# A change to a kernel

A Trainium2 kernel in Tile for eight cores. Each change is traced through the code before it is run; then its result is given, and at the end why.

## The inputs

From the reference program:

~~~python
D_MODEL = 1024
BATCH = 1
SEQ = 512
DEPTH = 2
GRID_W = 64
CTX_LEN = 256
MIX_WIDTH = D_MODEL
RET_WIDTH = MIX_WIDTH // 2
RET_HEADS = 8
RET_HEAD_DIM = RET_WIDTH // RET_HEADS
FOURIER_WIDTH = MIX_WIDTH // 4
FOURIER_GROUPS = 4
CONV_WIDTH = MIX_WIDTH // 4
CONV_GROUPS = 4
CHUNK = 128
ROPE_BASE = 10000.0
FFN_HIDDEN = ((8 * D_MODEL // 3 + 127) // 128) * 128
EPS = 1e-6
Q0 = 0
K0 = Q0 + RET_WIDTH
V0 = K0 + RET_WIDTH
G0 = V0 + RET_WIDTH
F0 = G0 + RET_WIDTH
CB0 = F0 + FOURIER_WIDTH
CC0 = CB0 + CONV_WIDTH
CH0 = CC0 + CONV_WIDTH
IN_WIDTH = CH0 + CONV_WIDTH
kernel_name = 'hybrid_retention_fourier_shortconv_dit'
_drawn_inputs = setup_float32
def setup_float32(seed: int = 0) -> dict:
    key = jax.random.key(0)
    ks = jax.random.split(key, 14)
    f32 = jnp.float32
    def nrm(k, shape, scale):
        return jax.random.normal(k, shape, f32) * scale
    base = np.log(2.0 ** (5.0 + np.arange(RET_HEADS)) - 1.0).astype(np.float32)
    return {
        'x': nrm(ks[0], (BATCH, SEQ, D_MODEL), 1.0),
        'c': nrm(ks[1], (BATCH, D_MODEL), 1.0),
        'ctx': nrm(ks[2], (BATCH, CTX_LEN, D_MODEL), 1.0),
        'c_ctx': nrm(ks[3], (D_MODEL,), 1.0),
        'w_mod': nrm(ks[4], (DEPTH, D_MODEL, 6 * D_MODEL), D_MODEL ** -0.5),
        'b_mod': nrm(ks[5], (DEPTH, 6 * D_MODEL), 0.02),
        'w_in': nrm(ks[6], (DEPTH, D_MODEL, IN_WIDTH), D_MODEL ** -0.5),
        'ret_decay_logit': jnp.asarray(base) + nrm(ks[7], (DEPTH, 2, RET_HEADS), 0.1),
        'mix_conv_w': nrm(ks[8], (DEPTH, 3, CONV_WIDTH), 3 ** -0.5),
        'w_out': nrm(ks[9], (DEPTH, MIX_WIDTH, D_MODEL), MIX_WIDTH ** -0.5),
        'ffn_w_up': nrm(ks[10], (DEPTH, D_MODEL, 2 * FFN_HIDDEN), D_MODEL ** -0.5),
        'ffn_conv_w': nrm(ks[11], (DEPTH, 3, 2 * FFN_HIDDEN), 3 ** -0.5),
        'ffn_w_down': nrm(ks[12], (DEPTH, FFN_HIDDEN, D_MODEL), FFN_HIDDEN ** -0.5),
        'final_norm_g': 1.0 + nrm(ks[13], (D_MODEL,), 0.05),
    }
def setup_float32(seed=0):
    import zlib
    import numpy as np
    out = dict(_drawn_inputs(seed))
    spreads = {}
    factors = {}
    for name, (base, spread) in spreads.items():
        noise = np.random.default_rng([zlib.crc32(name.encode()), seed]).standard_normal(out[name].shape)
        drawn = base * np.exp(spread * noise) if base else spread * noise
        out[name] = __import__('jax').numpy.asarray(drawn.astype(out[name].dtype))
    for name, factor in factors.items():
        out[name] = (out[name] * factor).astype(out[name].dtype)
    return out
def setup_inputs():
    return {k: jnp.asarray(v).astype(jnp.bfloat16) for k, v in setup_float32(0).items()}
~~~

## The kernel

This version passes the check below.

~~~python
import numpy as np
import ml_dtypes
import concourse.bass as bass
from concourse import mybir
F32 = mybir.dt.float32
BF = mybir.dt.bfloat16
ALU = mybir.AluOpType
ACTF = mybir.ActivationFunctionType
AXES = ("core_a", "core_b", "hbm")
GROUPS = [list(range(8))]
EPS = 1e-6
HP = 352
PS = (128, 128, 96)
def input_shard_spec():
    return {
        "c": (None, AXES),
        "c_ctx": (AXES,),
        "w_mod": (None, AXES, None),
        "ret_decay_logit": (None, None, AXES),
        "mix_conv_w": (None, None, AXES),
        "ffn_w_down": (None, AXES, None),
    }
def _bf(a):
    return np.ascontiguousarray(a.astype(ml_dtypes.bfloat16))
def _tables():
    tau = np.arange(256)[:, None].astype(np.float64)
    s = np.arange(256)[None, :].astype(np.float64)
    ae = 2 * np.pi * tau * (2 * s) / 512
    ao = 2 * np.pi * tau * (2 * s + 1) / 512
    dft = np.stack([np.cos(ae), -np.sin(ae), np.cos(ao), -np.sin(ao)], axis=1)
    dft = dft.reshape(2, 128, 4, 256).transpose(1, 0, 2, 3)
    c = np.arange(64)[:, None].astype(np.float64)
    ch = np.zeros((8, 64, 64))
    for r in range(8):
        cp = (r % 2) * 32 + np.arange(32)[None, :]
        ch[r, :, :32] = np.cos(2 * np.pi * c * cp / 64) / 8
        ch[r, :, 32:] = np.sin(2 * np.pi * c * cp / 64) / 8
    t = np.arange(512)
    freq = 10000.0 ** (-np.arange(16) / 16.0)
    ang = np.concatenate([(t // 64)[:, None] * freq, (t % 64)[:, None] * freq], axis=1).T
    cos = np.tile(np.cos(ang), (4, 1))
    sin = np.concatenate([-np.sin(ang), np.sin(ang)] * 2, axis=0)
    rope = np.stack([cos, sin], axis=1)
    perm = np.zeros((128, 128))
    for m in range(128):
        b, d = divmod(m, 64)
        perm[b * 64 + (d + 32) % 64, m] = 1.0
    misc = np.concatenate([np.eye(128), perm], axis=1)
    return _bf(dft), _bf(ch), _bf(rope), _bf(misc)
def kernel(tc, ins, outs):
    nc = tc.nc
    out = outs[0]
    dft_np, ch_np, rope_np, misc_np = _tables()
    dft_d = nc.inline_tensor(dft_np, name="dft_tab")
    ch_d = nc.inline_tensor(ch_np, name="ch_tab")
    rope_d = nc.inline_tensor(rope_np, name="rope_tab")
    misc_d = nc.inline_tensor(misc_np, name="misc_tab")
    pid = nc.sync.partition_id()
    import contextlib
    from concourse.mybir import EngineType as ET
    with contextlib.ExitStack() as es:
        es.enter_context(tc.manual_schedule(engines={ET.PE, ET.DVE, ET.Activation, ET.SP}))
        W = es.enter_context(tc.sbuf_pool(name="w", bufs=1))
        X = es.enter_context(tc.sbuf_pool(name="xch", bufs=1))
        T = es.enter_context(tc.sbuf_pool(name="tmp", bufs=2))
        PM = es.enter_context(tc.psum_pool(name="pm", bufs=4))
        PA = es.enter_context(tc.psum_pool(name="pa", bufs=2))
        PT = es.enter_context(tc.psum_pool(name="pt", bufs=1))
        PJ = es.enter_context(tc.psum_pool(name="pj", bufs=1))
        dma = nc.sync.dma_start
        V = nc.vector
        misc = W.tile([128, 256], BF, name="misc")
        cc_raw = W.tile([128, 2], BF, name="cc_raw")
        xnat = W.tile([128, 1024], BF, name="xnat")
        wmc = {}
        def load_wm(l, c):
            t = X.tile([128, 2048], BF, name=f"wm{l}{c}", tag="wm", bufs=3)
            dma(out=t[:], in_=ins["w_mod"][l, :, c * 2048:(c + 1) * 2048])
            wmc[l, c] = t
        brow = W.tile([96, 128], BF, name="brow")
        dl = W.tile([128, 4], BF, name="dl")
        cwrow = W.tile([6, 2, HP], BF, name="cwrow")
        grow = W.tile([8, 128], BF, name="grow")
        mcw = W.tile([128, 6], BF, name="mcw")
        rope = W.tile([128, 2, 512], BF, name="rope")
        dft = W.tile([128, 2, 4, 256], BF, name="dft")
        chd = W.tile([64, 64], BF, name="chd")
        wi = [W.tile([128, 8, 224], BF, name=f"wi{l}") for l in range(2)]
        wv = [W.tile([128, 8, 192], BF, name=f"wv{l}") for l in range(2)]
        wf = [W.tile([128, 8, 64], BF, name=f"wf{l}") for l in range(2)]
        wo = [W.tile([128, 1024], BF, name=f"wo{l}") for l in range(2)]
        wu = [W.tile([128, 8, 2, HP], BF, name=f"wu{l}") for l in range(2)]
        wd = [W.tile([128, 3, 1024], BF, name=f"wd{l}") for l in range(2)]
        def load_wi(l):
            src = ins["w_in"][l].rearrange("(k p) n -> p k n", p=128)
            dma(out=wf[l][:], in_=src[:, :, bass.ds((pid // 2) * 64 + 2048, 64)])
            for (w_, o, n, base) in ((wi, 0, 64, 0), (wi, 64, 64, 512), (wv, 0, 64, 1024), (wv, 128, 64, 1536)):
                dma(out=w_[l][:, :, o:o + n], in_=src[:, :, bass.ds(pid * 64 + base, n)])
            for (o, base) in ((192, 2304), (128, 2560), (160, 2816)):
                dma(out=wi[l][:, :, o:o + 32], in_=src[:, :, bass.ds(pid * 32 + base, 32)])
        def load_wo(l):
            dma(out=wo[l][0:64, :], in_=ins["w_out"][l, bass.ds(pid * 64, 64), :])
            dma(out=wo[l][96:128, :], in_=ins["w_out"][l, bass.ds(pid * 32 + 512, 32), :])
            dma(out=wo[l][64:96, :], in_=ins["w_out"][l, bass.ds(pid * 32 + 768, 32), :])
        def load_ffn(l):
            src = ins["ffn_w_up"][l].rearrange("(k p) n -> p k n", p=128)
            for k in range(0, 8, 4):
                dma(out=wu[l][:, k:k + 4, 0, :], in_=src[:, k:k + 4, bass.ds(pid * HP, HP)])
                dma(out=wu[l][:, k:k + 4, 1, :], in_=src[:, k:k + 4, bass.ds(pid * HP + 2816, HP)])
            for k in range(3):
                dma(out=wd[l][:PS[k], k, :], in_=ins["ffn_w_down"][l, 128 * k:128 * k + PS[k], :])
        nc.scalar.dma_start(out=cc_raw[:, 0:1], in_=ins["c"].rearrange("o p -> p o"))
        nc.scalar.dma_start(out=cc_raw[:, 1:2], in_=ins["c_ctx"].rearrange("(p o) -> p o", o=1))
        dma(out=xnat[0:32, :], in_=ins["ctx"][0, bass.ds(pid * 32, 32), :])
        dma(out=xnat[32:64, :], in_=ins["x"][0, bass.ds(pid * 32, 32), :])
        dma(out=xnat[64:96, :], in_=ins["x"][0, bass.ds(pid * 32 + 256, 32), :])
        load_wm(0, 0)
        dma(out=misc[:], in_=misc_d[:, :])
        dma(out=brow[:], in_=ins["b_mod"].rearrange("l (t c) -> (l t) c", c=128))
        dma(out=dl[:], in_=ins["ret_decay_logit"].rearrange("l d o -> o (l d)").broadcast_to([128, 4]))
        dma(out=chd[:], in_=ch_d[bass.ds(pid, 1), :, :].rearrange("o a b -> (o a) b"))
        load_wi(0)
        dma(out=mcw[0:32, :], in_=ins["mix_conv_w"].rearrange("l t c -> c (l t)"))
        ident = misc[:, 0:128]
        perm = misc[:, 128:256]
        def ag(dst, src, pat, stream):
            with tc.collective(replica_groups=GROUPS, shared_outs=[dst], sems=1, stream=stream) as cc:
                (r,) = cc.sems
                inc = cc.remote_dma_broadcast_einops(dst, src, remote_sem=r, repeat=pat)
                cc.wait_inc(r, inc, acquire=[dst])
        def ag2(dst, src, stream):
            with tc.collective(replica_groups=GROUPS, shared_outs=[dst[:]], sems=1, stream=stream) as cc:
                (r,) = cc.sems
                inc = cc.remote_dma_broadcast_einops(dst[:], src, remote_sem=r, repeat="R (p f) c -> S (R p) f c",
                                                     sizes={"f": 2})
                cc.wait_inc(r, inc, acquire=[dst[:]])
        def a2a(dst, src, stream):
            with tc.collective(replica_groups=GROUPS, shared_outs=[dst], sems=1, stream=stream) as cc:
                (r,) = cc.sems
                inc = cc.remote_dma_broadcast_einops(dst, src, remote_sem=r, rearrange="R p S f -> S p R f")
                cc.wait_inc(r, inc, acquire=[dst])
        BN = "CAB"
        I32 = mybir.dt.int32
        C0, C1, C2 = 0.63541677, -0.04858394, 0.00166861
        SV = float(np.sqrt(C2 * 2.0 ** -64))
        QA = C1 * 2.0 ** -64 / SV
        QB = C0 * 2.0 ** -64
        def neg_rsqrt(src, n, rows=128):
            xe = T.tile([rows, n], F32, name="rq_x", tag=f"rq_x{n}")
            t = T.tile([rows, n], F32, name="rq_t", tag=f"rq_t{n}")
            w = T.tile([rows, n], F32, name="rq_w", tag=f"rq_w{n}")
            r = T.tile([rows, n], F32, name="rq_r", tag=f"rq_r{n}", bufs=3)
            V.tensor_scalar(out=xe[:], in0=src, scalar1=EPS, scalar2=None, op0=ALU.add)
            V.tensor_scalar(out=t[:].bitcast(I32), in0=xe[:].bitcast(I32), scalar1=1, scalar2=-1,
                            op0=ALU.logical_shift_right, op1=ALU.bitwise_xor)
            V.scalar_tensor_tensor(out=w[:], in0=t[:], scalar=2.0 ** -64, in1=t[:], op0=ALU.mult, op1=ALU.mult)
            V.scalar_tensor_tensor(out=w[:], in0=w[:], scalar=SV * 2.0 ** -64, in1=xe[:], op0=ALU.mult, op1=ALU.mult)
            V.scalar_tensor_tensor(out=w[:], in0=w[:], scalar=QA, in1=w[:], op0=ALU.add, op1=ALU.mult)
            V.scalar_tensor_tensor(out=r[:], in0=w[:], scalar=QB, in1=t[:], op0=ALU.add, op1=ALU.mult)
            return r
        ones = W.tile([128, 128], BF, name="ones")
        V.memset(ones[:], 1.0 / 1024)
        lnb = W.tile([128, 1], F32, name="lnb")
        V.memset(lnb[:], float(np.log(0.125)))
        warm_ = W.tile([128, 512], BF, name="warm")
        V.memset(warm_[:], 0.0)
        dmy = W.tile([128, 1], F32, name="dmy")
        nc.scalar.activation(dmy[:], lnb[:], ACTF.Silu)
        cs = W.tile([128, 2], BF, name="cs")
        nc.scalar.activation(cs[:], cc_raw[:], ACTF.Silu)
        pj = PJ.tile([128, 512], F32, name="pj")
        def warm(n):
            for _ in range(n):
                nc.tensor.matmul(pj[:], lhsT=warm_[:, 0:128], rhs=warm_[:], start=True, stop=True)
        nb = W.tile([128, 96], F32, name="nb")
        mod = [W.tile([128, 48, 2], F32, name=f"mod{l}") for l in range(2)]
        mrc = {}
        def mods_send(l, t0, t1, stream):
            n = t1 - t0
            pm_ = PT.tile([128, n, 2], F32, name="pmod", tag="pt")
            for j in range(n):
                nc.tensor.matmul(pm_[:, j, :], lhsT=wmc[l, (t0 + j) // 16][:, ((t0 + j) % 16) * 128:((t0 + j) % 16 + 1) * 128],
                                 rhs=cs[:], start=True, stop=True)
            snd = X.tile([128, n * 2], F32, name=f"ms{l}_{t0}")
            rcv = X.tile([128, 8, n * 2], F32, name=f"mr{n}", tag="mr")
            V.tensor_copy(snd[:], pm_[:].rearrange("p a b -> p (a b)"))
            ag(rcv[:], snd[:], "R p f -> S p R f", stream)
            mrc[l, t0] = rcv
        def mods_recv(l, t0, t1):
            n = t1 - t0
            m = mod[l][:, t0:t1, :]
            V.tensor_reduce(out=m.rearrange("p a b -> p (a b)"), in_=mrc[l, t0][:].rearrange("p r f -> p f r"),
                            axis=mybir.AxisListType.X, op=ALU.add)
            V.tensor_tensor(out=m, in0=nb[:, l * 48 + t0:l * 48 + t1].unsqueeze(2).to_broadcast([128, n, 2]), in1=m,
                            op=ALU.subtract)
        sqn = T.tile([96, 1024], F32, name="sqn", bufs=1)
        msn = T.tile([96, 1], F32, name="msn", bufs=1)
        nc.scalar.activation(sqn[:], xnat[0:96, :], ACTF.Square, scale=1.0 / 32, accum_out=msn[:])
        rn = neg_rsqrt(msn[:], 1, 96)
        xh = T.tile([96, 1024], BF, name="xh", bufs=1)
        V.tensor_scalar(out=xh[:], in0=xnat[0:96, :], scalar1=rn[:], scalar2=None, op0=ALU.mult)
        mods_send(0, 0, 16, "M")
        def bt(ap):
            return ap.unsqueeze(2).to_broadcast([128, 8, 32])
        def bk(ap):
            return ap.unsqueeze(1).to_broadcast([128, 8, 32])
        ptx = PM.tile([128, 8, 96], BF, name="ptx", tag="mm")
        for k in range(8):
            nc.tensor.transpose(ptx[:, k, :], xh[:, k * 128:(k + 1) * 128], ident[0:96, 0:96])
        xg = []
        for b in range(3):
            hs = X.tile([128, 8, 32], BF, name=f"hs{b}")
            if b == 1:
                nc.scalar.copy(hs[:], ptx[:, :, 32 * b:32 * b + 32])
            else:
                V.tensor_copy(hs[:], ptx[:, :, 32 * b:32 * b + 32])
            hb = X.tile([128, 8, 8, 32], BF, name=f"h{b}")
            ag(hb[:], hs[:], "R p a b -> S p R a b", BN[b])
            xg.append(hb)
        xall = W.tile([128, 3, 8, 32], F32, name="xall")
        xr = [xall[:, b] for b in range(3)]
        def load_xr():
            p = PM.tile([128, 8, 96], BF, name="ptr", tag="mm")
            for k in range(8):
                nc.tensor.transpose(p[:, k, :], xnat[0:96, k * 128:(k + 1) * 128], ident[0:96, 0:96])
            V.tensor_copy(xall[:].rearrange("p b k t -> p k b t"), p[:].rearrange("p k (b t) -> p k b t", b=3))
        z = W.tile([128, 4], F32, name="dz")
        za = W.tile([128, 4], F32, name="dza")
        ld = W.tile([128, 4], F32, name="ld")
        V.tensor_scalar(out=z[:], in0=dl[:], scalar1=0.0, scalar2=None, op0=ALU.min)
        V.scalar_tensor_tensor(out=za[:], in0=z[:], scalar=2.0, in1=dl[:], op0=ALU.mult, op1=ALU.subtract)
        nc.scalar.activation(za[:], za[:], ACTF.Exp)
        nc.scalar.activation(za[:], za[:], ACTF.Ln, bias=1.0)
        V.tensor_tensor(out=ld[:], in0=z[:], in1=za[:], op=ALU.subtract)
        nl = W.tile([128, 4], F32, name="nl")
        V.tensor_scalar(out=nl[:], in0=ld[:], scalar1=-1.0, scalar2=None, op0=ALU.mult)
        eb_ = W.tile([128, 4], F32, name="eb_")
        for l in range(2):
            V.tensor_scalar(out=eb_[:, 2 * l:2 * l + 1], in0=ld[:, 2 * l:2 * l + 1], scalar1=512.0, scalar2=lnb[:],
                            op0=ALU.mult, op1=ALU.add)
            V.tensor_scalar(out=eb_[:, 2 * l + 1:2 * l + 2], in0=ld[:, 2 * l + 1:2 * l + 2], scalar1=256.0,
                            scalar2=lnb[:], op0=ALU.mult, op1=ALU.add)
        pb = PT.tile([128, 96], BF, name="pb", tag="pt")
        nc.tensor.transpose(pb[:], brow[:], ident[0:96, 0:96])
        V.tensor_scalar(out=nb[:], in0=pb[:], scalar1=-1.0, scalar2=None, op0=ALU.mult)
        nbv = nb[:].rearrange("p (l s t) -> p l s t", l=2, s=6)
        for s_ in (1, 4):
            V.tensor_scalar(out=nbv[:, :, s_, :], in0=nbv[:, :, s_, :], scalar1=-1.0, scalar2=None, op0=ALU.add)
        NU = 896
        dif = X.tile([128, NU], F32, name="dif", tag="wm", bufs=3)
        nc.gpsimd.iota(dif[:], pattern=[[1, NU]], base=-384, channel_multiplier=-1,
                       allow_small_or_imprecise_dtypes=True)
        Gm = [W.tile([128, NU], BF, name=f"G{l}") for l in range(2)]
        Gc = [W.tile([128, 640], BF, name=f"Gc{l}") for l in range(2)]
        def mask_act(l):
            lf, nlb = ld[:, 2 * l:2 * l + 1], nl[:, 2 * l + 1:2 * l + 2]
            a = X.tile([128, NU], F32, name="ma", tag="wm", bufs=3)
            e1 = X.tile([128, 640], F32, name="e1")
            e2 = X.tile([128, 640], F32, name="e2")
            nc.scalar.activation(a[:], dif[:], ACTF.Copy, scale=lf)
            nc.scalar.activation(e1[:], dif[:, 0:640], ACTF.Exp, bias=eb_[:, 2 * l:2 * l + 1], scale=lf)
            nc.scalar.activation(e2[:], dif[:, 0:640], ACTF.Exp, bias=eb_[:, 2 * l + 1:2 * l + 2], scale=nlb)
            return a, e1, e2
        def mask_min(l, m):
            V.scalar_tensor_tensor(out=m[0][:], in0=dif[:], scalar=nl[:, 2 * l + 1:2 * l + 2], in1=m[0][:],
                                   op0=ALU.mult, op1=ALU.min)
            nc.scalar.activation(Gm[l][:], m[0][:], ACTF.Exp, bias=lnb[:])
        def mask_fin(l, m):
            V.tensor_tensor(out=Gc[l][:], in0=m[1][:], in1=m[2][:], op=ALU.add)
            V.scalar_tensor_tensor(out=Gm[l][:, 384:512], in0=ident, scalar=0.125, in1=Gm[l][:, 384:512],
                                   op0=ALU.mult, op1=ALU.add)
        mk0 = mask_act(0)
        def prep_wi(l):
            wfT = T.tile([64, 8, 128], BF, name="wfT", bufs=1)
            p1 = PM.tile([64, 8, 128], BF, name="pwf", tag="mm")
            for k in range(8):
                nc.tensor.transpose(p1[:, k, :], wf[l][:, k, :], ident)
            V.tensor_copy(wfT[:, 0:4], p1[:, 0:4])
            nc.scalar.copy(wfT[:, 4:8], p1[:, 4:8])
            p2 = PM.tile([128, 8, 64], F32, name="mm", tag="mm")
            for k in range(8):
                nc.tensor.matmul(p2[:, k, :], lhsT=wfT[:, k, :], rhs=chd[:], start=True, stop=True)
            V.tensor_copy(wv[l][:, :, 64:128], p2[:])
        hbuf = {}
        def modulate(b):
            s = 0 if b > 0 else 1
            hm = X.tile([128, 8, 256], BF, name=f"hm{b}", tag=f"rc{b}")
            for k in range(8):
                V.tensor_scalar(out=hm[:, k, :].rearrange("p (r t) -> p r t", r=8), in0=xg[b][:, :, k, :],
                                scalar1=mod[0][:, 8 + k, s:s + 1], scalar2=mod[0][:, k, s:s + 1],
                                op0=ALU.mult, op1=ALU.subtract)
            hbuf[b] = hm[:].rearrange("p k t -> p k t")
        def gate(ap):
            V.memset(ap, 0.0)
        def loads0():
            gate(rope[0:1, 0, 0:1])
            dma(out=rope[:], in_=rope_d[:, :, :])
            dma(out=dft[:], in_=dft_d[:, :, :, :])
            load_wo(0)
            load_wm(0, 1)
            load_wm(0, 2)
            cwsrc = ins["ffn_conv_w"].rearrange("l t c -> (l t) c")
            dma(out=cwrow[:, 0, :], in_=cwsrc[:, bass.ds(pid * HP, HP)])
            dma(out=cwrow[:, 1, :], in_=cwsrc[:, bass.ds(pid * HP + 2816, HP)])
            load_ffn(0)
        mcwf = W.tile([128, 6], F32, name="mcwf")
        dg = W.tile([128, 6, 32], BF, name="dg")
        nc.gpsimd.tensor_copy(mcwf[0:32, :], mcw[0:32, :])
        for j in range(6):
            nc.gpsimd.tensor_scalar(out=dg[0:32, j, :], in0=ident[0:32, 0:32], scalar1=mcwf[0:32, j:j + 1],
                                    scalar2=None, op0=ALU.mult)
        rbuf, upre = {}, {}
        def red(b, mod_sc=None):
            s = 0 if b > 0 else 1
            ps = PA.tile([128, 8, 32], F32, name="psum_r", tag="pa")
            rc = rbuf[b]
            for r in range(8):
                nc.tensor.matmul(ps[:].rearrange("p a b -> p (a b)"), lhsT=ident, rhs=rc[:, r, :],
                                 start=(r == 0), stop=(r == 7))
            V.tensor_tensor(out=xr[b], in0=xr[b], in1=ps[:], op=ALU.subtract)
            sq = T.tile([128, 8, 32], BF, name="sq", bufs=3)
            nc.scalar.activation(sq[:], xr[b], ACTF.Square)
            u = T.tile([128, 8, 32], F32, name="upre", bufs=3)
            V.tensor_tensor(out=u[:], in0=xr[b], in1=bt(mod_sc(s)), op=ALU.mult)
            upre[b] = (sq, u)
        def sc_of(l, which):
            o = 24 * which + 8
            return lambda s: mod[l][:, o:o + 8, s]
        def stat(b):
            sq, u = upre[b]
            ps = PT.tile([128, 32], F32, name="pn", tag="pt")
            for k in range(8):
                nc.tensor.matmul(ps[:], lhsT=ones[:], rhs=sq[:, k, :], start=(k == 0), stop=(k == 7))
            return neg_rsqrt(ps[:], 32), u
        def nrm(b, l, which):
            s = 0 if b > 0 else 1
            rs, u = stat(b)
            h1 = T.tile([128, 8, 32], F32, name="h1")
            hs = X.tile([128, 32, 8] if which == 0 else [128, 8, 32], BF, name=f"hs{b}")
            hv = hs[:].rearrange("p t k -> p k t") if which == 0 else hs[:]
            V.tensor_tensor(out=h1[:], in0=u[:], in1=bk(rs[:]), op=ALU.mult)
            o = 24 * which
            V.tensor_tensor(out=hv, in0=h1[:], in1=bt(mod[l][:, o:o + 8, s]), op=ALU.subtract)
            if which == 0:
                hb = X.tile([128, 8, 32, 8], BF, name=f"h{b}")
                hbuf[b] = hb[:].rearrange("p r t k -> p k (r t)")
            else:
                hb = X.tile([128, 8, 8, 32], BF, name=f"h{b}")
                hbuf[b] = hb[:].rearrange("p r k t -> p k r t")
            ag(hb[:], hs[:], "R p a b -> S p R a b", BN[b])
        def proj_send(b, l, goff, lhs_fn, rhs_fn, nk):
            s = 0 if b > 0 else 1
            snd = X.tile([128, 8, 8, 32], BF, name=f"sd{b}")
            pss = []
            kg = [range(nk)] if nk < 3 else [range(nk - 1), [nk - 1]]
            for g, ks in enumerate(kg):
                for d in range(0, 8, 2):
                    if g == 0:
                        pss.append(PM.tile([128, 2, 256], F32, name="mm", tag="mm"))
                    ps = pss[d // 2]
                    for i in range(2):
                        for k in ks:
                            nc.tensor.matmul(ps[:, i, :], lhsT=lhs_fn(k, d + i), rhs=rhs_fn(k),
                                             start=(k == 0 and (nk == 1 or i == 0)),
                                             stop=(k == nk - 1 and (nk == 1 or i == 1)))
                    if g == len(kg) - 1:
                        for i in range(2):
                            o_ = snd[:, :, d + i, :]
                            i_ = ps[:, i, :].rearrange("p (s t) -> p s t", s=8)
                            g_ = mod[l][:, goff + d + i, s:s + 1]
                            if i:
                                V.tensor_scalar(out=o_, in0=i_, scalar1=g_, scalar2=None, op0=ALU.mult)
                            else:
                                nc.scalar.activation(o_, i_, ACTF.Copy, scale=g_)
            rc = X.tile([128, 8, 256], BF, name=f"rc{b}")
            a2a(rc[:], snd[:].rearrange("p s d t -> p s (d t)"), BN[b])
            rbuf[b] = rc
        NB = (256, 512)
        qT = [W.tile([64, n], BF, name=f"qT{i}") for i, n in enumerate(NB)]
        kT = W.tile([64, 768], BF, name="kT")
        vf = W.tile([128, 6, 128], BF, name="vf")
        sg = W.tile([128, 6, 64], BF, name="sg")
        ccb = W.tile([96, 768], BF, name="ccb")
        zp = [W.tile([32, n + 2], BF, name=f"zp{i}") for i, n in enumerate(NB)]
        for i, n in enumerate(NB):
            nc.gpsimd.memset(zp[i][:, 0:1], 0.0)
            nc.gpsimd.memset(zp[i][:, n + 1:n + 2], 0.0)
        y = [W.tile([128, n], BF, name=f"y{i}") for i, n in enumerate(NB)]
        def hk(b, k):
            return hbuf[b][:, k]
        def inproj(b, l, kv_only=False):
            c0 = 256 * b
            ps = PM.tile([128, 256], F32, name="mm", tag="mm")
            for k in range(8):
                nc.tensor.matmul(ps[:], lhsT=wi[l][:, k, 0:128], rhs=hk(b, k), start=(k == 0), stop=(k == 7))
            if b == 0:
                if not kv_only:
                    nc.scalar.copy(qT[0][:, :], ps[0:64, :])
                V.tensor_copy(kT[:, 0:256], ps[64:128, :])
            else:
                x0 = 256 * (b - 1)
                qk = T.tile([128, 256], BF, name="qk")
                nc.scalar.copy(qk[:], ps[:])
            if not kv_only:
                pc = PM.tile([96, 256], F32, name="mm", tag="mm")
                for k in range(8):
                    nc.tensor.matmul(pc[:], lhsT=wi[l][:, k, 128:224], rhs=hk(b, k), start=(k == 0), stop=(k == 7))
            if b > 0:
                pr = PA.tile([128, 256], F32, name="prope", tag="pa")
                nc.tensor.matmul(pr[:], lhsT=perm, rhs=qk[:], start=True, stop=True)
                ra = T.tile([128, 256], BF, name="ra")
                rb = T.tile([128, 256], BF, name="rb")
                V.tensor_tensor(out=ra[:], in0=qk[:], in1=rope[:, 0, x0:x0 + 256], op=ALU.mult)
                V.tensor_tensor(out=rb[:], in0=pr[:], in1=rope[:, 1, x0:x0 + 256], op=ALU.mult)
                V.tensor_tensor(out=qT[1][:, x0:x0 + 256], in0=ra[0:64, :], in1=rb[0:64, :], op=ALU.add)
                V.tensor_tensor(out=kT[:, c0:c0 + 256], in0=ra[64:128, :], in1=rb[64:128, :], op=ALU.add)
            if not kv_only:
                nc.scalar.copy(ccb[0:32, c0:c0 + 256], pc[0:32, :])
                nc.scalar.copy(ccb[64:96, c0:c0 + 256], pc[64:96, :])
                i, z0 = (0, 0) if b == 0 else (1, 256 * (b - 1))
                V.tensor_tensor(out=zp[i][:, 1 + z0:1 + z0 + 256], in0=pc[32:64, :],
                                in1=ccb[0:32, c0:c0 + 256], op=ALU.mult)
            nv = 64 if kv_only else 192
            pv = PM.tile([128, 2, 192], F32, name="mm", tag="mm")
            for j in range(2):
                for k in range(8):
                    nc.tensor.matmul(pv[:, j, 0:nv], lhsT=hbuf[b][:, k, 128 * j:128 * j + 128], rhs=wv[l][:, k, 0:nv],
                                     start=(k == 0), stop=(k == 7))
            nn = min(nv, 128)
            V.tensor_copy(vf[:, 2 * b:2 * b + 2, 0:nn], pv[:, :, 0:nn])
            if not kv_only:
                nc.scalar.activation(sg[:, 2 * b:2 * b + 2, :], pv[:, :, 128:192], ACTF.Silu)
        sts = {}
        def score(i, l, j):
            n = NB[i]
            ps = PM.tile([128, n], F32, name="mm", tag="mm")
            nc.tensor.matmul(ps[:], lhsT=kT[:, 128 * j:128 * j + 128], rhs=qT[i][:, :], start=True, stop=True)
            jt = j if i == 0 else j - 2
            if i == 1 and j < 2:
                g = Gc[l][:, 128 - 128 * j:128 - 128 * j + n]
            else:
                g = Gm[l][:, 384 - 128 * jt:384 - 128 * jt + n]
            st = T.tile([128, n], BF, name="st", tag=f"st{i}", bufs=6 if i else 2)
            V.tensor_tensor(out=st[:], in0=ps[:], in1=g, op=ALU.mult)
            sts[i, j] = st
        po_, pg_, rr_ = {}, {}, {}
        def ov(i, tiles):
            nt = NB[i] // 128
            po = PA.tile([128, nt, 64], F32, name="po", tag="pa")
            for t in range(nt):
                for jj, j in enumerate(tiles):
                    nc.tensor.matmul(po[:, t, :], lhsT=sts[i, j][:, 128 * t:128 * t + 128], rhs=vf[:, j, 0:64],
                                     start=(jj == 0), stop=(jj == len(tiles) - 1))
            po_[i] = po
        def head_norm(i):
            nt = NB[i] // 128
            t0 = 0 if i == 0 else 2
            po = po_[i]
            osq = T.tile([128, nt, 64], F32, name="osq", tag=f"osq{i}", bufs=1)
            nc.scalar.activation(osq[:], po[:], ACTF.Square, scale=0.125)
            pg = T.tile([128, nt, 64], BF, name="pg", tag=f"pg{i}", bufs=1)
            V.tensor_tensor(out=pg[:], in0=po[:], in1=sg[:, t0:t0 + nt, :], op=ALU.mult)
            ms = T.tile([128, nt], F32, name="ms", tag=f"ms{i}")
            V.tensor_reduce(out=ms[:], in_=osq[:], axis=mybir.AxisListType.X, op=ALU.add)
            rr = neg_rsqrt(ms[:], nt)
            yn = T.tile([128, nt, 64], BF, name="yn", tag=f"yn{i}", bufs=1)
            V.tensor_tensor(out=yn[:], in0=pg[:], in1=rr[:].unsqueeze(2).to_broadcast([128, nt, 64]), op=ALU.mult)
            rr_[i] = yn
        def head_out(i):
            nt = NB[i] // 128
            py = PM.tile([64, nt, 128], BF, name="mm", tag="mm")
            for t in range(nt):
                nc.tensor.transpose(py[:, t, :], rr_[i][:, t, :], ident)
            nc.scalar.mul(y[i][0:64, :], py[:].rearrange("p a b -> p (a b)"), -1.0)
        def mconv(i, l):
            n = NB[i]
            c0 = 0 if i == 0 else 256
            pc = PA.tile([128, n], F32, name="pcv", tag="pa")
            for t in range(3):
                nc.tensor.matmul(pc[64:96, :], lhsT=dg[0:32, 3 * l + t, :], rhs=zp[i][:, t:t + n],
                                 start=(t == 0), stop=(t == 2), tile_position=(0, 64))
            V.tensor_tensor(out=y[i][64:96, :], in0=pc[64:96, :], in1=ccb[64:96, c0:c0 + n], op=ALU.mult)
        def four(i):
            if i == 0:
                pf = PA.tile([128, 256], F32, name="pf", tag="pa")
                for k in range(4):
                    kt, cs_ = divmod(k, 2)
                    nc.tensor.matmul(pf[96:128, :], lhsT=vf[:, kt, 64 + 32 * cs_:96 + 32 * cs_], rhs=dft[:, kt, cs_, :],
                                     start=(k == 0), stop=(k == 3), tile_position=(0, 96))
                nc.scalar.mul(y[0][96:128, :], pf[96:128, :], 1.0 / 16)
            else:
                fs = T.tile([128, 2, 2, 64], BF, name="fs", bufs=1)
                V.tensor_tensor(out=fs[:, 0], in0=vf[:, 2:4, 64:128], in1=vf[:, 4:6, 64:128], op=ALU.add)
                V.tensor_tensor(out=fs[:, 1], in0=vf[:, 2:4, 64:128], in1=vf[:, 4:6, 64:128], op=ALU.subtract)
                pf = PA.tile([128, 2, 256], F32, name="pf", tag="pa")
                for eo in range(2):
                    for k in range(4):
                        kt, cs_ = divmod(k, 2)
                        nc.tensor.matmul(pf[96:128, eo, :], lhsT=fs[:, eo, kt, 32 * cs_:32 * cs_ + 32],
                                         rhs=dft[:, kt, 2 * eo + cs_, :], start=(k == 0), stop=(k == 3),
                                         tile_position=(0, 96))
                nc.scalar.mul(y[1][96:128, :].rearrange("p (s e) -> p e s", e=2), pf[96:128, :, :], 512.0 ** -0.5)
        def wout(b, l):
            i, z0 = (0, 0) if b == 0 else (1, 256 * (b - 1))
            proj_send(b, l, 16, lambda k, d: wo[l][:, d * 128:d * 128 + 128], lambda k: y[i][:, z0:z0 + 256], 1)
        cw = W.tile([128, 3, 2, 6], F32, name="cw")
        def prep_cw():
            for k in range(3):
                pc = PT.tile([128, 2, 6], BF, name="pcw", tag="pt")
                for v in range(2):
                    nc.tensor.transpose(pc[:PS[k], v, :], cwrow[:, v, 128 * k:128 * k + PS[k]], ident[0:6, 0:6])
                V.tensor_copy(cw[:PS[k], k], pc[:PS[k]])
        ub = [W.tile([128, 3, 2, n + 2], BF, name=f"ub{i}") for i, n in enumerate(NB)]
        for i, n in enumerate(NB):
            nc.gpsimd.memset(ub[i][:, :, :, 0:1], 0.0)
            nc.gpsimd.memset(ub[i][:, :, :, n + 1:n + 2], 0.0)
        aT = [W.tile([128, 3, n], BF, name=f"aT{i}") for i, n in enumerate(NB)]
        def up(b, l, p):
            i, z0 = (0, 0) if b == 0 else (1, 256 * (b - 1))
            m = PS[p]
            ps = PM.tile([128, 2, 256], F32, name="mm", tag="mm")
            for v in range(2):
                for k in range(8):
                    nc.tensor.matmul(ps[:m, v, :], lhsT=wu[l][:, k, v, 128 * p:128 * p + m], rhs=hk(b, k),
                                     start=(k == 0), stop=(k == 7))
            nc.scalar.copy(ub[i][:m, p, :, 1 + z0:1 + z0 + 256], ps[:m])
        def fconv(b, l, p):
            i = 0 if b == 0 else 1
            t0, t1 = ((0, 256), (0, 255), (255, 512))[b]
            n = t1 - t0
            m = PS[p]
            cv = T.tile([128, 2, 258], BF, name="cv")
            sl = T.tile([128, 258], BF, name="sl")
            for v in (1, 0):
                u = ub[i][:m, p, v, :]
                c_ = cw[:m, p, v, 3 * l:3 * l + 3]
                V.tensor_scalar(out=cv[:m, v, 0:n], in0=u[:, t0 + 1:t1 + 1], scalar1=c_[:, 1:2], scalar2=None, op0=ALU.mult)
                for t in (0, 2):
                    V.scalar_tensor_tensor(out=cv[:m, v, 0:n], in0=u[:, t0 + t:t1 + t], scalar=c_[:, t:t + 1],
                                           in1=cv[:m, v, 0:n], op0=ALU.mult, op1=ALU.add)
                if v:
                    nc.scalar.activation(sl[:m, 0:n], cv[:m, 1, 0:n], ACTF.Silu)
            V.tensor_tensor(out=aT[i][:m, p, t0:t1], in0=cv[:m, 0, 0:n], in1=sl[:m, 0:n], op=ALU.mult)
        def down(b, l):
            i, z0 = (0, 0) if b == 0 else (1, 256 * (b - 1))
            proj_send(b, l, 40, lambda k, d: wd[l][:PS[k], k, d * 128:d * 128 + 128],
                      lambda k: aT[i][:PS[k], k, z0:z0 + 256], 3)
        prep_wi(0)
        mods_recv(0, 0, 16)
        modulate(0)
        loads0()
        mask_min(0, mk0)
        modulate(1)
        inproj(0, 0)
        modulate(2)
        inproj(1, 0)
        mask_fin(0, mk0)
        inproj(2, 0)
        for j in (2, 3, 4, 5):
            score(1, 0, j)
        mconv(1, 0)
        score(1, 0, 0)
        score(1, 0, 1)
        four(1)
        prep_cw()
        load_xr()
        mods_send(0, 16, 48, "M")
        ov(1, (2, 3, 4, 5, 0, 1))
        head_norm(1)
        score(0, 0, 0)
        score(0, 0, 1)
        mconv(0, 0)
        four(0)
        mods_recv(0, 16, 48)
        head_out(1)
        wout(1, 0)
        ov(0, (0, 1))
        wout(2, 0)
        head_norm(0)
        mk1 = mask_act(1)
        red(1, sc_of(0, 1))
        head_out(0)
        nrm(1, 0, 1)
        red(2, sc_of(0, 1))
        wout(0, 0)
        nrm(2, 0, 1)
        mask_min(1, mk1)
        red(0, sc_of(0, 1))
        nrm(0, 0, 1)
        mask_fin(1, mk1)
        def ffn_chain(units, l, hooks=None):
            prev = None
            for n_, u in enumerate(units):
                up(u[0], l, u[1])
                if prev:
                    fconv(prev[0], l, prev[1])
                prev = u
                for f in (hooks or {}).get(n_, ()):
                    f()
            fconv(prev[0], l, prev[1])
        def loads1():
            gate(wi[1][0:1, 0, 0:1])
            gate(wf[1][0:1, 0, 0:1])
            for h in range(3):
                load_wm(1, h)
            load_wi(1)
            load_wo(1)
            load_ffn(1)
            dma(out=grow[:], in_=ins["final_norm_g"].rearrange("(t c) -> t c", c=128))
        AB = [(b, p) for b in (1, 2) for p in range(3)]
        ffn_chain(AB, 0, {0: (loads1,)})
        mods_send(1, 0, 48, "M")
        down(1, 0)
        down(2, 0)
        mods_recv(1, 0, 48)
        red(1, sc_of(1, 0))
        prep_wi(1)
        nrm(1, 1, 0)
        up(0, 0, 0)
        red(2, sc_of(1, 0))
        fconv(0, 0, 0)
        up(0, 0, 1)
        nrm(2, 1, 0)
        fconv(0, 0, 1)
        up(0, 0, 2)
        fconv(0, 0, 2)
        down(0, 0)
        inproj(1, 1)
        red(0, sc_of(1, 0))
        inproj(2, 1)
        nrm(0, 1, 0)
        for j in (2, 3, 4, 5):
            score(1, 1, j)
        mconv(1, 1)
        four(1)
        inproj(0, 1, kv_only=True)
        score(1, 1, 0)
        score(1, 1, 1)
        ov(1, (2, 3, 4, 5, 0, 1))
        head_norm(1)
        head_out(1)
        wout(1, 1)
        wout(2, 1)
        red(1, sc_of(1, 1))
        nrm(1, 1, 1)
        red(2, sc_of(1, 1))
        nrm(2, 1, 1)
        gT = W.tile([128, 8], F32, name="gT")
        pgt = PT.tile([128, 8], BF, name="pg", tag="pt")
        nc.tensor.transpose(pgt[:], grow[:], ident[0:8, 0:8])
        V.tensor_scalar(out=gT[:], in0=pgt[:], scalar1=-1.0, scalar2=None, op0=ALU.mult)
        ffn_chain(AB, 1)
        down(1, 1)
        down(2, 1)
        for b in (1, 2):
            red(b, lambda s: gT[:, :])
            rs, u = stat(b)
            hf = T.tile([128, 8, 32], BF, name="hf")
            V.tensor_tensor(out=hf[:], in0=u[:], in1=bk(rs[:]), op=ALU.mult)
            fn = X.tile([32, 1024], BF, name=f"fn{b}", tag=f"sd{b}")
            pf = PM.tile([32, 8, 128], BF, name="mm", tag="mm")
            for k in range(8):
                nc.tensor.transpose(pf[:, k, :], hf[:, k, :], ident)
            V.tensor_copy(fn[:, 0:512], pf[:, 0:4].rearrange("p a b -> p (a b)"))
            nc.scalar.copy(fn[:, 512:1024], pf[:, 4:8].rearrange("p a b -> p (a b)"))
            fr = X.tile([128, 2, 1024], BF, name=f"fr{b}", tag="wm", bufs=3)
            ag2(fr, fn[:], BN[b])
            r0 = 256 * (b - 1)
            dma(out=out[0, r0:r0 + 256, :].rearrange("(p f) d -> p f d", f=2), in_=fr[:])
~~~

## The check

Each version is built for the chip and then run in the instruction-level simulator with its race detector on. The run must end, and the outputs must be finite and agree with the reference within bounds. A version can fail by a data race, a semaphore race, a deadlock, NaN or inf, wrong values, a read of memory that it has not written, or a refusal by the build. The simulator fills memory that was never written with NaN and refuses most reads of bytes that still belong to an earlier tile. Tile gives a tile its slot at its first write; tiles of one tag take their slots in the order in which the code first writes them, while other ready work may be reordered; a deadlock over slots is found when the kernel is built.

## Change 1, to the kernel above

~~~diff
--- before.py
+++ after.py
@@ -231,15 +231,18 @@
         V.scalar_tensor_tensor(out=za[:], in0=z[:], scalar=2.0, in1=dl[:], op0=ALU.mult, op1=ALU.subtract)
         nc.scalar.activation(za[:], za[:], ACTF.Exp)
         nc.scalar.activation(za[:], za[:], ACTF.Ln, bias=1.0)
-        V.tensor_tensor(out=ld[:], in0=z[:], in1=za[:], op=ALU.subtract)
         nl = W.tile([128, 4], F32, name="nl")
-        V.tensor_scalar(out=nl[:], in0=ld[:], scalar1=-1.0, scalar2=None, op0=ALU.mult)
         eb_ = W.tile([128, 4], F32, name="eb_")
-        for l in range(2):
-            V.tensor_scalar(out=eb_[:, 2 * l:2 * l + 1], in0=ld[:, 2 * l:2 * l + 1], scalar1=512.0, scalar2=lnb[:],
-                            op0=ALU.mult, op1=ALU.add)
-            V.tensor_scalar(out=eb_[:, 2 * l + 1:2 * l + 2], in0=ld[:, 2 * l + 1:2 * l + 2], scalar1=256.0,
-                            scalar2=lnb[:], op0=ALU.mult, op1=ALU.add)
+        lsum = W.tile([128, 2], F32, name="lsum")
+        def decay_scalars():
+            V.tensor_tensor(out=ld[:], in0=z[:], in1=za[:], op=ALU.subtract)
+            V.tensor_scalar(out=nl[:], in0=ld[:], scalar1=-1.0, scalar2=None, op0=ALU.mult)
+            V.tensor_tensor(out=lsum[:], in0=ld[:, 0:4:2], in1=ld[:, 1:4:2], op=ALU.add)
+            for l in range(2):
+                V.tensor_scalar(out=eb_[:, 2 * l:2 * l + 1], in0=ld[:, 2 * l:2 * l + 1], scalar1=512.0,
+                                scalar2=lnb[:], op0=ALU.mult, op1=ALU.add)
+                V.tensor_scalar(out=eb_[:, 2 * l + 1:2 * l + 2], in0=ld[:, 2 * l + 1:2 * l + 2], scalar1=256.0,
+                                scalar2=lnb[:], op0=ALU.mult, op1=ALU.add)
         pb = PT.tile([128, 96], BF, name="pb", tag="pt")
         nc.tensor.transpose(pb[:], brow[:], ident[0:96, 0:96])
         V.tensor_scalar(out=nb[:], in0=pb[:], scalar1=-1.0, scalar2=None, op0=ALU.mult)
@@ -255,28 +258,27 @@
         def mask_act(l):
             lf, nlb = ld[:, 2 * l:2 * l + 1], nl[:, 2 * l + 1:2 * l + 2]
             a = X.tile([128, NU], F32, name="ma", tag="wm", bufs=3)
-            e1 = X.tile([128, 640], F32, name="e1")
-            e2 = X.tile([128, 640], F32, name="e2")
-            nc.scalar.activation(a[:], dif[:], ACTF.Copy, scale=lf)
+            e1 = X.tile([128, 640], F32, name="e1", tag="sd0" if l == 0 else "sd2")
+            e2 = X.tile([128, 640], F32, name="e2", tag="sd1" if l == 0 else "fq")
+            bq = X.tile([128, NU], F32, name="mb", tag="mb")
+            nc.scalar.activation(a[:], dif[:], ACTF.Copy, scale=nlb)
+            nc.gpsimd.tensor_scalar(out=bq[:], in0=dif[:], scalar1=0.0, scalar2=lsum[:, l:l + 1], op0=ALU.max, op1=ALU.mult)
+            nc.gpsimd.tensor_tensor(out=a[:], in0=a[:], in1=bq[:], op=ALU.add)
             nc.scalar.activation(e1[:], dif[:, 0:640], ACTF.Exp, bias=eb_[:, 2 * l:2 * l + 1], scale=lf)
             nc.scalar.activation(e2[:], dif[:, 0:640], ACTF.Exp, bias=eb_[:, 2 * l + 1:2 * l + 2], scale=nlb)
-            return a, e1, e2
-        def mask_min(l, m):
-            V.scalar_tensor_tensor(out=m[0][:], in0=dif[:], scalar=nl[:, 2 * l + 1:2 * l + 2], in1=m[0][:],
-                                   op0=ALU.mult, op1=ALU.min)
-            nc.scalar.activation(Gm[l][:], m[0][:], ACTF.Exp, bias=lnb[:])
-        def mask_fin(l, m):
-            V.tensor_tensor(out=Gc[l][:], in0=m[1][:], in1=m[2][:], op=ALU.add)
+            nc.gpsimd.tensor_tensor(out=Gc[l][:], in0=e1[:], in1=e2[:], op=ALU.add)
+            return a
+        def mask_exp(l, a):
+            nc.scalar.activation(Gm[l][:], a[:], ACTF.Exp, bias=lnb[:])
             V.scalar_tensor_tensor(out=Gm[l][:, 384:512], in0=ident, scalar=0.125, in1=Gm[l][:, 384:512],
                                    op0=ALU.mult, op1=ALU.add)
-        mk0 = mask_act(0)
         def prep_wi(l):
             wfT = T.tile([64, 8, 128], BF, name="wfT", bufs=1)
             p1 = PM.tile([64, 8, 128], BF, name="pwf", tag="mm")
             for k in range(8):
                 nc.tensor.transpose(p1[:, k, :], wf[l][:, k, :], ident)
             V.tensor_copy(wfT[:, 0:4], p1[:, 0:4])
-            nc.scalar.copy(wfT[:, 4:8], p1[:, 4:8])
+            V.tensor_copy(wfT[:, 4:8], p1[:, 4:8])
             p2 = PM.tile([128, 8, 64], F32, name="mm", tag="mm")
             for k in range(8):
                 nc.tensor.matmul(p2[:, k, :], lhsT=wfT[:, k, :], rhs=chd[:], start=True, stop=True)
@@ -297,11 +299,11 @@
             dma(out=rope[:], in_=rope_d[:, :, :])
             dma(out=dft[:], in_=dft_d[:, :, :, :])
             load_wo(0)
-            load_wm(0, 1)
-            load_wm(0, 2)
             cwsrc = ins["ffn_conv_w"].rearrange("l t c -> (l t) c")
             dma(out=cwrow[:, 0, :], in_=cwsrc[:, bass.ds(pid * HP, HP)])
             dma(out=cwrow[:, 1, :], in_=cwsrc[:, bass.ds(pid * HP + 2816, HP)])
+            load_wm(0, 1)
+            load_wm(0, 2)
             load_ffn(0)
         mcwf = W.tile([128, 6], F32, name="mcwf")
         dg = W.tile([128, 6, 32], BF, name="dg")
@@ -321,7 +323,7 @@
             sq = T.tile([128, 8, 32], BF, name="sq", bufs=3)
             nc.scalar.activation(sq[:], xr[b], ACTF.Square)
             u = T.tile([128, 8, 32], F32, name="upre", bufs=3)
-            V.tensor_tensor(out=u[:], in0=xr[b], in1=bt(mod_sc(s)), op=ALU.mult)
+            nc.gpsimd.tensor_tensor(out=u[:], in0=xr[b], in1=bt(mod_sc(s)), op=ALU.mult)
             upre[b] = (sq, u)
         def sc_of(l, which):
             o = 24 * which + 8
@@ -378,7 +380,7 @@
         NB = (256, 512)
         qT = [W.tile([64, n], BF, name=f"qT{i}") for i, n in enumerate(NB)]
         kT = W.tile([64, 768], BF, name="kT")
-        vf = W.tile([128, 6, 128], BF, name="vf")
+        vf = W.tile([128, 6, 192], BF, name="vf")
         sg = W.tile([128, 6, 64], BF, name="sg")
         ccb = W.tile([96, 768], BF, name="ccb")
         zp = [W.tile([32, n + 2], BF, name=f"zp{i}") for i, n in enumerate(NB)]
@@ -426,10 +428,10 @@
                 for k in range(8):
                     nc.tensor.matmul(pv[:, j, 0:nv], lhsT=hbuf[b][:, k, 128 * j:128 * j + 128], rhs=wv[l][:, k, 0:nv],
                                      start=(k == 0), stop=(k == 7))
-            nn = min(nv, 128)
-            V.tensor_copy(vf[:, 2 * b:2 * b + 2, 0:nn], pv[:, :, 0:nn])
-            if not kv_only:
-                nc.scalar.activation(sg[:, 2 * b:2 * b + 2, :], pv[:, :, 128:192], ACTF.Silu)
+            V.tensor_copy(vf[:, 2 * b:2 * b + 2, 0:nv], pv[:, :, 0:nv])
+        def gates(i):
+            t0, nt = ((0, 2), (2, 4))[i]
+            nc.scalar.activation(sg[:, t0:t0 + nt, :], vf[:, t0:t0 + nt, 128:192], ACTF.Silu)
         sts = {}
         def score(i, l, j):
             n = NB[i]
@@ -444,14 +446,16 @@
             V.tensor_tensor(out=st[:], in0=ps[:], in1=g, op=ALU.mult)
             sts[i, j] = st
         po_, pg_, rr_ = {}, {}, {}
-        def ov(i, tiles):
+        def ov(i, tiles, first, last):
             nt = NB[i] // 128
-            po = PA.tile([128, nt, 64], F32, name="po", tag="pa")
-            for t in range(nt):
-                for jj, j in enumerate(tiles):
+            if first:
+                po_[i] = PA.tile([128, nt, 64], F32, name="po", tag="pa")
+            po = po_[i]
+            for jj, j in enumerate(tiles):
+                for t in range(nt):
                     nc.tensor.matmul(po[:, t, :], lhsT=sts[i, j][:, 128 * t:128 * t + 128], rhs=vf[:, j, 0:64],
-                                     start=(jj == 0), stop=(jj == len(tiles) - 1))
-            po_[i] = po
+                                     start=(first and jj == 0 and t == 0),
+                                     stop=(last and jj == len(tiles) - 1 and t == nt - 1))
         def head_norm(i):
             nt = NB[i] // 128
             t0 = 0 if i == 0 else 2
@@ -479,6 +483,10 @@
             for t in range(3):
                 nc.tensor.matmul(pc[64:96, :], lhsT=dg[0:32, 3 * l + t, :], rhs=zp[i][:, t:t + n],
                                  start=(t == 0), stop=(t == 2), tile_position=(0, 64))
+            return pc
+        def mconv_out(i, pc):
+            n = NB[i]
+            c0 = 0 if i == 0 else 256
             V.tensor_tensor(out=y[i][64:96, :], in0=pc[64:96, :], in1=ccb[64:96, c0:c0 + n], op=ALU.mult)
         def four(i):
             if i == 0:
@@ -490,8 +498,8 @@
                 nc.scalar.mul(y[0][96:128, :], pf[96:128, :], 1.0 / 16)
             else:
                 fs = T.tile([128, 2, 2, 64], BF, name="fs", bufs=1)
-                V.tensor_tensor(out=fs[:, 0], in0=vf[:, 2:4, 64:128], in1=vf[:, 4:6, 64:128], op=ALU.add)
-                V.tensor_tensor(out=fs[:, 1], in0=vf[:, 2:4, 64:128], in1=vf[:, 4:6, 64:128], op=ALU.subtract)
+                nc.gpsimd.tensor_tensor(out=fs[:, 0], in0=vf[:, 2:4, 64:128], in1=vf[:, 4:6, 64:128], op=ALU.add)
+                nc.gpsimd.tensor_tensor(out=fs[:, 1], in0=vf[:, 2:4, 64:128], in1=vf[:, 4:6, 64:128], op=ALU.subtract)
                 pf = PA.tile([128, 2, 256], F32, name="pf", tag="pa")
                 for eo in range(2):
                     for k in range(4):
@@ -546,48 +554,56 @@
             proj_send(b, l, 40, lambda k, d: wd[l][:PS[k], k, d * 128:d * 128 + 128],
                       lambda k: aT[i][:PS[k], k, z0:z0 + 256], 3)
         prep_wi(0)
+        warm(6)
         mods_recv(0, 0, 16)
         modulate(0)
         loads0()
-        mask_min(0, mk0)
+        decay_scalars()
+        ma0 = mask_act(0)
         modulate(1)
         inproj(0, 0)
         modulate(2)
+        ma1 = mask_act(1)
         inproj(1, 0)
-        mask_fin(0, mk0)
+        mask_exp(0, ma0)
+        mask_exp(1, ma1)
         inproj(2, 0)
         for j in (2, 3, 4, 5):
             score(1, 0, j)
-        mconv(1, 0)
+        pcx = mconv(1, 0)
+        gates(1)
+        ov(1, (2,), True, False)
         score(1, 0, 0)
+        ov(1, (3,), False, False)
         score(1, 0, 1)
         four(1)
-        prep_cw()
+        ov(1, (4, 5, 0, 1), False, True)
+        mconv_out(1, pcx)
         load_xr()
+        head_norm(1)
         mods_send(0, 16, 48, "M")
-        ov(1, (2, 3, 4, 5, 0, 1))
-        head_norm(1)
+        gates(0)
         score(0, 0, 0)
         score(0, 0, 1)
-        mconv(0, 0)
+        pcc = mconv(0, 0)
         four(0)
+        mconv_out(0, pcc)
+        prep_cw()
+        head_out(1)
         mods_recv(0, 16, 48)
-        head_out(1)
         wout(1, 0)
-        ov(0, (0, 1))
+        ov(0, (0, 1), True, True)
         wout(2, 0)
         head_norm(0)
-        mk1 = mask_act(1)
+        warm(2)
         red(1, sc_of(0, 1))
         head_out(0)
+        warm(2)
         nrm(1, 0, 1)
+        wout(0, 0)
         red(2, sc_of(0, 1))
-        wout(0, 0)
+        warm(4)
         nrm(2, 0, 1)
-        mask_min(1, mk1)
-        red(0, sc_of(0, 1))
-        nrm(0, 0, 1)
-        mask_fin(1, mk1)
         def ffn_chain(units, l, hooks=None):
             prev = None
             for n_, u in enumerate(units):
@@ -608,7 +624,7 @@
             load_ffn(1)
             dma(out=grow[:], in_=ins["final_norm_g"].rearrange("(t c) -> t c", c=128))
         AB = [(b, p) for b in (1, 2) for p in range(3)]
-        ffn_chain(AB, 0, {0: (loads1,)})
+        ffn_chain(AB, 0, {0: (loads1, lambda: red(0, sc_of(0, 1))), 1: (lambda: nrm(0, 0, 1),)})
         mods_send(1, 0, 48, "M")
         down(1, 0)
         down(2, 0)
@@ -629,26 +645,36 @@
         red(0, sc_of(1, 0))
         inproj(2, 1)
         nrm(0, 1, 0)
+        gates(1)
         for j in (2, 3, 4, 5):
             score(1, 1, j)
-        mconv(1, 1)
+        pcx = mconv(1, 1)
+        ov(1, (2, 3), True, False)
         four(1)
+        mconv_out(1, pcx)
+        ov(1, (4, 5), False, False)
+        warm(4)
         inproj(0, 1, kv_only=True)
         score(1, 1, 0)
         score(1, 1, 1)
-        ov(1, (2, 3, 4, 5, 0, 1))
+        ov(1, (0, 1), False, True)
         head_norm(1)
+        warm(8)
         head_out(1)
         wout(1, 1)
         wout(2, 1)
+        warm(3)
         red(1, sc_of(1, 1))
+        warm(3)
         nrm(1, 1, 1)
         red(2, sc_of(1, 1))
+        warm(4)
         nrm(2, 1, 1)
         gT = W.tile([128, 8], F32, name="gT")
         pgt = PT.tile([128, 8], BF, name="pg", tag="pt")
         nc.tensor.transpose(pgt[:], grow[:], ident[0:8, 0:8])
         V.tensor_scalar(out=gT[:], in0=pgt[:], scalar1=-1.0, scalar2=None, op0=ALU.mult)
+        warm(8)
         ffn_chain(AB, 1)
         down(1, 1)
         down(2, 1)
~~~

### Trace

1. The hunks in the diff's order.
 - The decay scalars move into `decay_scalars()`, with a new `lsum` [128,2] F32 in W.
 - `mask_act` is rewritten. `a` stays in X tag `wm` (bufs=3). `e1` takes tag `sd0`/`sd2`, `e2` takes `sd1`/`fq`, and a new `bq` has tag `mb`. Three Pool operations are added. `mask_min`/`mask_fin` become `mask_exp`, and the early `mk0 = mask_act(0)` is removed.
 - In `prep_wi`, the second half copy moves from ScalarE to VectorE.
 - In `loads0`, the two `cwrow` loads now precede `load_wm(0, 1)` and `load_wm(0, 2)`.
 - In `red`, `u` moves to Pool.
 - `vf` grows from 128 to 192 columns. `gates` reads `vf[..., 128:192]` into `sg`.
 - `ov` takes `first, last` and uses one start per bank (tag `pa`, bufs=2).
 - `mconv` is split from `mconv_out`. The two `fs` operations in `four` move to Pool.
 - The layer-0 sequence is reordered: `mask_act` now comes after `loads0()`, and `warm` matmuls go to `pj`. `red(0)`/`nrm(0)` become hooks.
 - The layer-1 sequence gets split `ov` calls and more `warm`.

2. Decay scalars. `z`, `za` and `lnb` are written above. `decay_scalars()` writes `ld`, `nl`, `lsum` and `eb_` before `mask_act(0)` reads them. `ld[:, 0:4:2]` selects columns 0 and 2, `1:4:2` selects 1 and 3, so `lsum[:, l]` is lf+lb for layer l. The names are closed by the call `decay_scalars()` placed one line above `ma0 = mask_act(0)`.

3. Mask arithmetic. `a = nlb*dif`, where nlb = -lb. Then `bq = max(dif,0)*(lf+lb)` and `a += bq`. For d > 0: -lb·d + lf·d + lb·d = lf·d. For d < 0: -lb·d. With lf and lb negative, this equals min(lf·d, -lb·d), the old value. The Pool operands `dif`, `lsum`, `a`, `bq`, `e1`, `e2` and `Gc` are all in SBUF. Values agree.

4. Tag `wm`, three slots. Do the tiles still fit in their order of first write? The order in the changed code is:
 - `wm00`, by `load_wm(0, 0)`: slot 0.
 - `dif`, by `nc.gpsimd.iota(dif[:], ...)`: slot 1.
 - `wm01`, by `load_wm(0, 1)` in `loads0()`: slot 2.
 - `wm02`, by `load_wm(0, 2)`: waits for a release. `mods_send(0, 0, 16, "M")` is the last reader of `wm00` and precedes it, so slot 0.
 - `ma0`, by `nc.scalar.activation(a[:], dif[:], ACTF.Copy, scale=nlb)` in `mask_act(0)`: needs one of `dif`, `wm01`, `wm02` to be released.
 - `ma1`, from `mask_act(1)`, after that.

5. Who releases a slot for `ma0`? `dif` is read by `mask_act(0)` itself after the write of `a` (`bq`, `e1`, `e2`), then again by all of `mask_act(1)`. It cannot be free. `wm01` and `wm02` are read by `mods_send(0, 16, 48, "M")`: its lhsT is `wmc[l, (t0 + j) // 16]`, with j=0 giving tile 1, j=15 tile 1, j=16 tile 2 and j=31 tile 2. So `ma0` waits for PE matmuls in that call.

6. Does that call wait for `ma0`? The printed PE order before it is `score(1, 0, 2..5)`, `mconv`, `ov(1, (2,), True, False)`, `score(1, 0, 0)`, `ov(1, (3,), False, False)`, `score(1, 0, 1)`, `four(1)`, `ov(1, (4, 5, 0, 1), ...)`, `load_xr`, then `mods_send`. `ov` reads `sts[1, 2]`, written by `V.tensor_tensor(out=st[:], in0=ps[:], in1=g, ...)` with `g` from `Gm[0]`. `Gm[0]` is written by `mask_exp(0, ma0)` from `a`. The cycle is `ma0` write → `Gm[0]` → `st` → `ov` on PE → `mods_send(0,16,48)` on PE → release of `wm01`/`wm02` → `ma0` write.

7. Could PE take `mods_send` ahead of `ov`? Its matmuls need only `cs`, the two weight tiles and the `pt` bank, so by data alone they could run early. But PE, DVE, Activation and SP are listed in `tc.manual_schedule(engines={ET.PE, ET.DVE, ET.Activation, ET.SP})`, whose name and the hand-interleaved listing indicate program order there. The builder's body for it is not printed.

8. Did the earlier code meet the same count? There `ma0` was third (slot 2) because `mk0 = mask_act(0)` stood before `loads0()`. `wm01` took slot 0 after `wm00`. `wm02` took slot 2 after `mask_min(0, mk0)` and its Exp read `ma0`. `ma1` came after `mods_send(0, 16, 48)`. Every wait pointed backwards there. In the changed code `dif`, `wm01`, `wm02`, `ma0` and `ma1` must all be live, five tiles for three slots.

9. Could `ma0` take its slot before `wm02`? Both writes sit on different queues, but tiles of one tag are first written in code order, and `loads0()` precedes `mask_act(0)`. The escape is closed by that rule.

10. PSUM tag `pa`, two banks. `pcx` and `po` are both live when `four(1)` writes `pf`. `pcx` is released by `mconv_out(1, pcx)`, a VectorE operation whose predecessors are the score products. Those need earlier PE matmuls and the masks, not `pf`. So `four(1)` waits and then proceeds. The same holds in layer 1. No cycle here.

11. `ov` with one start: t=0 of the first tile clears the bits of the bank. The Trainium skill's PSUM page says a matmul without `first_mm` overwrites where the bit is clear and adds where set, so t=1..3 overwrite on their first j and then accumulate. Groups have disjoint columns. Values hold.

12. `vf[..., 128:192]`: written for b=1 and 2 by `V.tensor_copy(vf[:, 2*b:2*b+2, 0:nv], ...)` with nv=192 before `gates(1)`. For b=0 in layer 0 it is written before `gates(0)`. Layer 1 uses kv_only for b=0 and calls only `gates(1)`. No unwritten read.

13. Shared tags `sd0`, `sd1`, `sd2`: `e1`/`e2` are last read by the Pool add into `Gc`. The `snd` tiles follow in `wout`. `e1` at 2560 bytes fits the 4096-byte slot. `red`'s `u` on Pool reads SBUF `xr` and `mod`; the PSUM read of `ps` stays on VectorE. The `fs` operations read `vf` in SBUF.

14. The hooks: `red(0)` reads `rbuf[0]` from `wout(0, 0)`, which precedes; `nrm(0, 0, 1)` follows `red(0)` and precedes `up(0, 0, 0)`. Ordered.

15. Weighing: the slot cycle of steps 4 to 9 is met at build time and on every schedule that keeps PE in listed order. The other places close. The forecast is a deadlock over the `wm` slots, with the remaining doubt lying in the unprinted behaviour of `manual_schedule`.

Verdict before the run: it deadlocks (chance of passing: 9 in 100).

### Result

The version deadlocked.

~~~text
concourse.bass_interp.DeadlockException: Deadlock detected!
Tile rc1_746 (needed by I-747, InstRemoteDMABroadcastHostgenTriggerAnt from kernel.py::138) is waiting for a slot of tag 'rc1' (without tag= or offset=, a tile's tag is its name) of pool 'xch' (bufs=1); all of that tag's slots are held by hm1_378.
Tile mb_440 (needed by I-442, InstTensorScalarPtr from kernel.py::265) is waiting for a slot of tag 'mb' (without tag= or offset=, a tile's tag is its name) of pool 'xch' (bufs=1); all of that tag's slots are held by mb_371.
Tile mm_458 (needed by I-459, InstMatmult from kernel.py::409) is waiting for a slot of tag 'mm' (without tag= or offset=, a tile's tag is its name) of pool 'pm' (bufs=4); all of that tag's slots are held by mm_387, mm_398, mm_410, mm_447.
Tile ma_368 (needed by I-372, InstActivation from kernel.py::264) is waiting for a slot of tag 'wm' of pool 'xch' (bufs=3); all of that tag's slots are held by dif_265, wm01_350, wm02_352.
If the tiles on a line above must be live at the same time, raise bufs= for their tag or give some of them another tag.
Core 0, ins I-374, InstTensorTensor from kernel.py::266 deadlocked waiting for instruction I-372, InstActivation from kernel.py::264 to complete in instruction I-374
Core 0, ins I-375, InstActivation from kernel.py::267 deadlocked waiting for instruction I-372, InstActivation from kernel.py::264 to start in instruction I-375
Core 0, ins I-376, InstActivation from kernel.py::268 deadlocked waiting for instruction I-375, InstActivation from kernel.py::267 to start in instruction I-376
Core 0, ins I-377, InstTensorTensor from kernel.py::269 deadlocked waiting for instruction I-376, InstActivation from kernel.py::268 to complete in instruction I-377
Core 0, ins I-377, InstTensorTensor from kernel.py::269 deadlocked waiting for instruction I-375, InstActivation from kernel.py::267 to complete in instruction I-377
[cut]
~~~

## Trying a fix

Steps 4 to 9 found it: `ma_368`, needed by I-372, waits on tag `wm`, whose three slots `dif_265`, `wm01_350` and `wm02_352` hold. Both masks must get slots before the two weight tiles; moving those loads below `mask_act(1)` supplies that without more memory.

~~~diff
--- before.py
+++ after.py
@@ -303,6 +303,4 @@
             dma(out=cwrow[:, 0, :], in_=cwsrc[:, bass.ds(pid * HP, HP)])
             dma(out=cwrow[:, 1, :], in_=cwsrc[:, bass.ds(pid * HP + 2816, HP)])
-            load_wm(0, 1)
-            load_wm(0, 2)
             load_ffn(0)
         mcwf = W.tile([128, 6], F32, name="mcwf")
@@ -565,4 +563,6 @@
         modulate(2)
         ma1 = mask_act(1)
+        load_wm(0, 1)
+        load_wm(0, 2)
         inproj(1, 0)
         mask_exp(0, ma0)
~~~

The first writes become `wm00`, `dif`, `ma0`, `ma1`, `wm01`, `wm02`. `ma1` takes the slot of `wm00`, `wm01` that of `dif` after `mask_act(1)`, and `wm02` that of `ma0` after `mask_exp(0, ma0)`. None of these releases needs a later load or `mods_send(0, 16, 48, "M")`. Space is unchanged. The risk is a second fault behind the first, in the Pool work or the shared `sd` tags; the traced orders there close, so a pass is likely. Chance of passing: 83 in 100.

The patched version passed the check.

The run confirms that the patch cures the fault in the simulator; the patched version was not run on a chip. It gives up the place of both `wm` loads ahead of `load_ffn(0)` and their early start. "Both masks must get slots before the two weight tiles" holds only while masks and weights share three slots and both `mask_act` calls and `mask_exp(0, ma0)` keep their places: a tag of their own for the masks, if space allows, is another place to mend.

## Why change 1 failed

The deciding rule, that tiles of one tag are first written in code order, comes from the check's text. With it, a tile that finds all slots of its tag held waits until the readers of one holder are done. It waits for ever when every holder has a reader that needs the waiting tile, by data or by queue order.

In the first kernel `mk0 = mask_act(0)` stood before `loads0()`, so layer 0's mask got its slot ahead of both weight tiles. Layer 1's mask came after `mods_send(0, 16, 48, "M")`, when the weight tiles were already spent.

On a chip. The build stops while the instructions are being ordered, so no program exists and nothing reaches a chip.

The trace in hindsight. Steps 4 to 6 decided it, and step 9 closed the escape.

Step 8's count for the changed code holds. In listed order Activation writes `ma1` before `mask_exp(0, ma0)` reads `ma0`, and `mask_act(1)` reads `dif` after that write, so with `wm01` and `wm02` held all five must overlap. The cycle already closes with four of them: `dif`, `wm01`, `wm02` and `ma0`.

The false sentence in step 8 is "Every wait pointed backwards there". In the first kernel `load_wm(0, 2)` in `loads0()` waited for the Exp of `mask_min(0, mk0)`, which is listed after it. That wait was harmless, because the Exp needs no load that stands behind `load_wm(0, 2)`.

Step 7 rested on the unprinted body of `manual_schedule`; the result bears out the listed order on PE, since no early `mods_send` freed a slot. The patched version keeps the `pa`, `ov`, `vf`, `sd` and hook lines of steps 10 to 14, and its pass bears those steps out in the simulator.

To carry over. When a tile's first write moves past other first writes of the same pool tag, list the tag's tiles in the new order and check that, for each tile that finds every slot held, at least one holder has no reader that waits on that tile, by data, by queue order or through a slot of another tag.
